# A change to a kernel

A Trainium2 kernel in raw Bass. Each change is traced through the code before it is run; then its result is given, and at the end why.

## The inputs

From the reference program:

~~~python
D_MODEL = 1024
BATCH = 1
SEQ = 256
DEPTH = 2
N_MIXERS = 2
N_MLSTM_LAYERS = (DEPTH + N_MIXERS - 1) // N_MIXERS
N_ATTN_LAYERS = DEPTH // N_MIXERS
MLSTM_HEADS = 4
MLSTM_QK_DIM = D_MODEL // (2 * MLSTM_HEADS)
MLSTM_V_DIM = D_MODEL // MLSTM_HEADS
MLSTM_CHUNK = 128
MLSTM_N_GATES = 4 * MLSTM_HEADS
MLSTM_IN_WIDTH = 2 * MLSTM_HEADS * MLSTM_QK_DIM + 2 * D_MODEL + MLSTM_N_GATES
FGATE_BIAS_LO = 3.0
FGATE_BIAS_HI = 6.0
ATTN_HEAD_DIM = 64
ATTN_Q_HEADS = D_MODEL // ATTN_HEAD_DIM
ATTN_KV_HEADS = 4
ATTN_GROUP = ATTN_Q_HEADS // ATTN_KV_HEADS
WINDOW = 128
ATTN_BLOCK = 128
ATTN_IN_WIDTH = (ATTN_Q_HEADS + 2 * ATTN_KV_HEADS) * ATTN_HEAD_DIM
ROPE_THETA = 10000.0
D_FF = -(-(8 * D_MODEL) // (3 * 256)) * 256
EPS = 1e-6
DEPTH_2 = 1
N_META = 16
BLOCK_Q = 128
RMS_EPS = 1e-6
MLA_HEADS = 16
MLA_Q_RANK = 256
MLA_KV_RANK = 128
MLA_NOPE_DIM = 64
MLA_ROPE_DIM = 32
MLA_V_DIM = 64
MLA_WIDTH = MLA_HEADS * MLA_V_DIM
FOX_HEADS = 16
FOX_HEAD_DIM = 64
def setup_inputs(seed=0):
    out = dict(first_inputs(seed))
    for name, value in second_inputs(seed + 1).items():
        if name != "x":
            out[name + "_2"] = value
    return out
def setup_inputs(seed=0):
    import zlib
    import numpy as np
    out = dict(_drawn_inputs(seed))
    spreads = {}
    factors = {'mlstm_norm_w': 3.129, 'attn_sink': 40.634, 'norm_ffn_w': 3.12}
    for name, (base, spread) in spreads.items():
        noise = np.random.default_rng([zlib.crc32(name.encode()), seed]).standard_normal(out[name].shape)
        drawn = base * np.exp(spread * noise) if base else spread * noise
        out[name] = __import__('jax').numpy.asarray(drawn.astype(out[name].dtype))
    for name, factor in factors.items():
        out[name] = (out[name] * factor).astype(out[name].dtype)
    return out
~~~

## The kernel

This version passes the check below. Parts that the changes do not touch are left out, as marked.

~~~python
from contextlib import ExitStack
import numpy as np
import concourse.bass as bass
from concourse import mybir
from concourse.alu_op_type import AluOpType as ALU
F32 = mybir.dt.float32
F32R = mybir.dt.float32r
I32 = mybir.dt.int32
ACT = mybir.ActivationFunctionType
AX = mybir.AxisListType.X
P = 128
R = 2
S = P * R
M = 16
L = M + S
D = 1024
KT = D // P
# ... lines 18 to 23 left out
NH = 16
FB = 11
TWO_PI = 2.0 * np.pi
C_MQ, C_MK, C_MV, C_MO, C_MOUT = 0, 1, 2, 4, 6
C_FFN = (8, 24)
C_AKV, C_AQ, C_AOUT = 19, 20, 22
C_C0, C_FK, C_FQ, C_FV, C_ZM, C_GA, C_BRM, C_ZF, C_GB, C_BRF, C_OUT = 35, 36, 38, 40, 42, 43, 46, 48, 49, 52, 54
N_CHUNKS = 56
STRIDE = {"zm": 2, "ga": 2, "zf": 3, "gb": 1}
U_GATES, U_DOWN, U_K, U_V, U_Q = 0, (1, 23), 45, 46, 47
# ... lines 34 to 36 left out
for _name, _n in (("norm_mix0", 8), ("norm_mix1", 8), ("norm_ffn0", 8), ("norm_ffn1", 8), ("mlstm_norm", 8),
                  ("pre_norm", 8), ("norm_final", 8), ("q_norm", 2), ("kv_norm", 1), ("b_gate", 4), ("fox_b", 1), ("inv_freq", 1),
# ... lines 39 to 41 left out
N_PC = _at
L0_CONST = 2 * P + H0 * P
L1_CONST = R * S
# ... lines 45 to 50 stand in the diff
RIDERS += [[("fq", 2 * n), ("fq", 2 * n + 1)] for n in range(4)]
RIDERS += token_major("fv", ts=(0, 1, 2)) + token_major("zm", (0,)) + token_major("ga", (0,))
RIDERS += token_major("zm", (1,)) + token_major("ga", (1,)) + token_major("brm") + token_major("zf", (0,)) + token_major("gb") + token_major("zf", (1,))
# ... lines 54 to 78 left out
USE = acc_plan()
# ... lines 80 to 82 left out
ST_TILES = {"x0": 8, "m_out": 8, "f0": 8, "x1": 8, "a_out": 8, "f1": 8, "u": 8, "cqkv": 3, "o_mla": 8, "o_fox": 8, "mixed": 8}
# ... lines 84 to 101 left out
ST = {}
_at = 0
for _name, _n in ST_TILES.items():
    ST[_name] = _at
# ... lines 106 to 108 left out
def two_blocks(nc, w_main, w_side, params, rows, c_l0, c_l1, c_b2, ident_d, x_d, meta_d, pos_d, out_d):
    ctx = ExitStack()
    with ctx:
# ... lines 112 to 115 left out
        bank = [ctx.enter_context(nc.psum_tensor(f"bank{i}", [P, 512], F32)) for i in range(8)]
# ... lines 117 to 127 left out
        x_hi = sb("x_hi", [P, KT, L], F32R)
        x_lo = sb("x_lo", [P, KT, L], F32R)
# ... lines 130 to 133 left out
        stat = sb("stat", [P, 32])
        small = sb("small", [P, 42])
        ffn_nat = sb("ffn_nat", [P, 2, R, 256])
        zero_r = g_hi[:, 512:512 + P]
        arena = sb("arena", [P, 17232])
        def ar(off, *shape):
            n = int(np.prod(shape))
            v = arena[:, off:off + n]
            names = "abcd"[:len(shape)]
            if len(shape) == 1:
                return v
            return v.rearrange(f"p ({' '.join(names)}) -> p {' '.join(names)}", **dict(zip(names[1:], shape[1:])))
        def pcol(name, k=0, n=1):
            return par[:, PC[name] + k:PC[name] + k + n]
# ... lines 148 to 151 left out
        cst_h = g_hi[:, :].rearrange("p (k t) -> p k t", k=3)
        cst_l = g_lo[:, :].rearrange("p (k t) -> p k t", k=3)
        XN = ar(4224, R, D)
# ... lines 155 to 171 left out
        cosT, sinT, a_o = ar(14720, S), ar(14976, S), ar(6272, R, D)
        a_sw, a_tmp, ang = ar(8320, 2, S), ar(8832, 2, S), ar(9344, 3, S)
        pos_i = ar(11648, S).bitcast(I32)
        a_sm, a_pt = ar(10112, 2, R, S), ar(11136, 4, P)
        fkT, fqT, f_v, f_vm = ar(0, 8, L), ar(2176, 8, S), s_raw[:, :, :], ar(6272, D)
        kT, v_m, v_mm = ar(7296, NH, L), ar(11648, R, D), ar(13696, D)
        o_fox, y_mix = ar(7296, R, D), ar(9344, R, D)
        q_h, sm, pt = ar(14720, 2, S), ar(15232, 2, 416), ar(16064, 640)
        b2c, b2k = ar(16704, L + S), ar(15232, L + P)
        c_mask, q_tab, k_tab, k_sum = b2c[:, 0:L], b2c[:, L:], b2k[:, 0:L], b2k[:, L:]
        cn, cqn = ar(7296, 3, KC0), ar(7296 + 3 * KC0, 3, 384)
# ... lines 183 to 189 stand in the diff
        ncum = ffn_flat[0:NH, 512:512 + L]
        cum_hl, cum_sel = g_hi[:, 0:L], g_lo[:, 0:NH]
        r_row = ffn_nat[:, :, :, :].rearrange("p a r n -> p (a r n)")[:, 0:L]
        z_t = ffn_nat[:, :, :, :].rearrange("p a r n -> p a (r n)")
        row_g = ar(6272, D)
# ... lines 195 to 200 left out
        tp_ready, st_hi_ok, st_lo_ok = sem("tp_ready"), sem("st_hi_ok"), sem("st_lo_ok")
        xn_ready = sem("xn_ready")
        h_ready, h_half = sem("h_ready"), sem("h_half")
# ... lines 204 to 206 left out
        hg_ok = sem("hg_ok")
        rs_ok, rb_ps = sem("rs_ok"), sem("rb_ps")
        ss_ok = sem("ss_ok")
        in_landed, meta_landed, c0_landed, c1_landed, c2_landed = (
            sem("in_landed"), sem("meta_landed"), sem("c0_landed"), sem("c1_landed"), sem("c2_landed"))
# ... lines 212 to 227 left out
        k_ok, vz_ok, cum_ok = sem("k_ok"), sem("vz_ok"), sem("cum_ok")
        f_ps, f1_ok, f2_ok, ncum_ok, kpe_ps, kp_ok, kr_ps = (
            sem(n) for n in ("f_ps", "f1_ok", "f2_ok", "ncum_ok", "kpe_ps", "kp_ok", "kr_ps"))
# ... lines 231 to 233 left out
        def _(sp):
# ... lines 235 to 256 left out
            def ffn(layer):
                c0, u0 = C_FFN[layer] + 2, U_DOWN[layer] + 2
# ... lines 259 to 276 left out
            for i, (r, part) in enumerate(OUT_PARTS):
                sp.wait_ge(z_ok, Z_GATED + i + 1)
                sp.dma_start(out_rows[:, r, part], XN[:, r, part]).then_inc(out_landed, 16)
            sp.wait_ge(out_landed, 16 * len(OUT_PARTS))
        @block.gpsimd
        def _(pool):
# ... lines 283 to 290 left out
            for hh in range(H0):
# ... lines 292 to 305 left out
                pool.tensor_scalar(og, og, 1.0, None, ALU.add).then_inc(og1_ok, 1)
            pool.wait_ge(h_ready, 1)
            pool.dma_start(hm[0:M, :], meta_d).then_inc(meta_landed, 16)
            pool.dma_start(a_mask, c_l1.rearrange("p (r s) -> p r s", r=R)).then_inc(c1_landed, 16)
            pool.dma_start(pos_i[:, :], pos_d.to_broadcast([P, S])).then_inc(pos_landed, 16)
            pool.wait_ge(h_ready, 3)
            pool.dma_start(b2c, c_b2[:, 0:L + S]).then_inc(c2_landed, 16)
            pool.dma_start(b2k, c_b2[:, L + S:]).then_inc(c2_landed, 16)
            pool.dma_start(row_g, rows[0]).then_inc(rowg_landed[0], 16)
            pool.memset(v_mm, 0.0).then_inc(vz_ok, 1)
            pool.wait_ge(hg_ok, R)
            pool.memset(f_vm, 0.0).then_inc(vz_ok, 1)
            pool.wait_ge(o_ok, 3 * NH)
            pool.dma_start(row_g, rows[1]).then_inc(rowg_landed[1], 16)
        @block.tensor
        def _(pe):
            def mm3(out, ah, al, bh, bl, first, last):
                pe.matmul(out, ah, bh, start=first, stop=False)
# ... lines 324 to 346 left out
            def part_b(c, key, b, t0, k0=0, k1=KT):
                bank_ = acc_wait(key) if k0 == 0 else acc[USE[key] % 2]
                for k in range(k0, k1):
                    if k % 4 == 0:
                        pe.wait_ge(w_lo_ok, 2 * c + k // 4 + 1)
                    ins = mm3(bank_[:, 0:L - t0], w_hi[:, c % 2, k, b * P:(b + 1) * P], w_lo[:, c % 2, k, b * P:(b + 1) * P],
                              x_hi[:, k, t0:L], x_lo[:, k, t0:L], k == 0, k == KT - 1)
                if k1 == KT:
                    done(ins, key)
# ... lines 356 to 358 left out
            def to_stationary(name, src, sem_, value, meta=None, ks=None):
                if sem_ is not None:
                    pe.wait_ge(sem_, value)
                for k in range(ST_TILES[name]) if ks is None else ks:
                    n = ST[name] + k
                    if n >= 2:
                        pe.wait_ge(st_lo_ok, n if tp_bank(n) is tp_bank(n - 1) else n - 1)
                    b = tp_bank(n)
                    if meta is not None:
                        pe.transpose(b[:, 0:M], meta(k), ident[0:M, 0:M])
                    for r in range(R):
                        ins = pe.transpose(b[:, M + r * P:M + (r + 1) * P], src(r, k), ident[:, :])
                    ins.then_inc(tp_ready, 1)
# ... lines 372 to 384 left out
            def st_wait(name, k=None):
                pe.wait_ge(st_lo_ok, ST[name] + (ST_TILES[name] if k is None else k + 1))
# ... lines 387 to 397 left out
            def rows_ready(value):
                return {0: lambda: pe.wait_ge(xn_ready, value)}
# ... lines 400 to 480 left out
            def ffn(layer, mixer):
                name, c0, u0 = f"ffn{layer}", C_FFN[layer], U_DOWN[layer]
                n0 = USE[(name, 0, 0)]
                def up(f, j, transposes):
                    slot = (c0 + j) % 2
                    for r in range(R):
                        b_ = (n0 + r) % 2
                        pe.wait_ge(acc_free[b_], (n0 + r) // 2 + f)
                        for k in range(KT):
                            if r == 0 and k % 4 == 0:
                                pe.wait_ge(w_lo_ok, 2 * (c0 + f) + k // 4 + 1)
# ... lines 492 to 505 left out
                def down(f, first=False, final=False):
                    pe.wait_ge(g_lo_ok, FB * layer + f + 1)
# ... lines 508 to 532 left out
                for k in range(KT):
# ... lines 534 to 536 left out
                    st_wait(f"f{layer}", k)
# ... lines 538 to 541 left out
                    if k % 4 == 0:
                        pe.wait_ge(w_lo_ok, 2 * c0 + k // 4 + 1)
# ... lines 544 to 557 left out
            streamed("x1", residual_rows, {0: lambda: pe.wait_ge(h_half, 1), 4: lambda: pe.wait_ge(h_ready, 2)},
                     [tiles_a(C_AKV, ("av", r), r, 256, 512) for r in range(R)])
            part_b(C_AKV, ("ak", 0), 0, M)
            pe.wait_ge(rs_ok, 2)
# ... lines 562 to 616 left out
            def tile_c0(i, t):
                return lambda k: part_a(C_C0, ("c0", i), t, k, k + 1, n1=KC0)
            pe.wait_ge(um_lo, 1)
            streamed("u", residual_rows, {0: lambda: pe.wait_ge(h_half, 2), 4: lambda: pe.wait_ge(h_ready, 4)},
                     [tile_c0(0, 2), tile_c0(1, 0)])
            part_a(C_C0, ("c0", 2), 1, 0, KT, n1=KC0)
            pe.wait_ge(ru_ok, 1)
# ... lines 624 to 631 stand in the diff
                ins = pe.transpose(bank[4][0:NH, a:a + n], cn[0:n, t, 448:464], ident[0:n, 0:n])
            ins.then_inc(f_ps, 1)
# ... lines 634 to 645 stand in the diff
                pe.wait_ge(s_lo_ok, U_K + 1)
                sl = U_K % 2
                done(mm3(b[:, 0:L], s_hi[:, sl, p * P:(p + 1) * P], s_lo[:, sl, p * P:(p + 1) * P],
                         cst_h[:, 2, :], cst_l[:, 2, :], True, True), ("uk", p))
# ... lines 650 to 737 left out
            pe.wait_ge(k_ok, 1)
# ... lines 739 to 791 left out
        def _(act):
            def split_main(c, slot):
                for g in range(2):
                    act.wait_ge(w_landed[g], 16 * c + 16)
                    act.activation(w_hi[:, slot, 4 * g:4 * g + 4, :], w_raw[:, g, :, :], ACT.Copy).then_inc(w_hi_ok, 1)
            def split_side(u, after=None):
                act.wait_ge(s_landed[u % 2], 16 * (u // 2 + 1))
                if after is not None:
                    act.wait_ge(acc_ready[USE[after] % 2], USE[after] // 2 + 1)
                act.activation(s_hi[:, u % 2, :], s_raw[:, u % 2, :], ACT.Copy).then_inc(s_hi_ok, 1)
# ... lines 802 to 805 left out
            def freed(ins, key):
                ins.then_inc(acc_free[USE[key] % 2], 1)
                if key in LAST and [key] not in RIDERS and LAST[key] + 2 < N_CHUNKS:
                    split_main(LAST[key] + 2, LAST[key] % 2)
# ... lines 810 to 812 left out
            def split_st(name, hi, scale=None, a=M, ks=None, after=None):
                for k in range(ST_TILES[name]) if ks is None else ks:
                    n = ST[name] + k
                    act.wait_ge(tp_ready, n + 1)
                    if after is not None and k == 0:
                        act.wait_ge(*after)
                    sc = 1.0 if scale is None else scale(k)
                    act.activation(hi(k), tp_bank(n)[:, a:L], ACT.Copy, scale=sc).then_inc(st_hi_ok, 1)
            def sums(name, src, after, value, scratch=XN):
                act.wait_ge(after, value)
                for r in range(R):
                    ins = act.activation(scratch[:, r, :], src[:, r, :], ACT.Square, accum_out=stat[:, r:r + 1])
                ins.then_inc(ss_ok, 1)
            def x_tile(t, a=M):
                return lambda k: t[:, k, a:L]
# ... lines 828 to 835 left out
            def split_half(c, slot, g):
                act.wait_ge(w_landed[g], 16 * c + 16)
                act.activation(w_hi[:, slot, 4 * g:4 * g + 4, :], w_raw[:, g, :, :], ACT.Copy).then_inc(w_hi_ok, 1)
# ... lines 839 to 858 left out
            for b in range(4):
                carry(mkT[:, b, :], ("mk", b), S)
                if b == 1:
# ... lines 862 to 864 left out
                    act.activation(row_b[0:H0, :, :], row_b[0:H0, :, :], ACT.Ln, bias=1.0).then_inc(fe_ok, 1)
            for c in range(2):
                for r in range(R):
                    if c == 0:
                        carry(v_aug[:, r, 0:2, 0:DV], ("mv", c, r))
                        act.wait_ge(kn_ps, r + 1)
                        act.activation(m_kn[:, r, :, :], bank[4][:, :].rearrange("p (a b) -> p a b", a=H0), ACT.Copy).then_inc(kn_ok, 1)
# ... lines 872 to 878 left out
            act.activation(mcol[:, 16:40], bank[5][:, 16:40], ACT.Exp).then_inc(mc_ok, 1)
            def squares(hh):
                act.wait_ge(n_done, 2 * hh + 2)
                for r in range(R):
                    ins = act.activation(m_sq[:, 4 * r + hh, :], XN[:, r, hh * DV:(hh + 1) * DV], ACT.Square,
                                         accum_out=stat[:, 4 * (hh // 2) + 2 * r + hh % 2:4 * (hh // 2) + 2 * r + hh % 2 + 1])
                if hh % 2:
                    ins.then_inc(ss_ok, 1)
            for hh in range(H0):
# ... lines 888 to 890 left out
                act.activation(m_ei[:, :, :], bank[2][:, 0:2 * P], ACT.Exp).then_inc(ei_ok, 1)
# ... lines 892 to 904 left out
                for d in range(2):
# ... lines 906 to 909 left out
                    act.activation(m_c[:, d, :], bank[5][:, 0:VW], ACT.Copy).then_inc(c_ok, 1)
                for r in range(R):
                    n = 4 * hh + 2 * r
                    act.wait_ge(rd_ok, 2 * hh + r + 1)
                    act.activation(XN[:, r, hh * DV:(hh + 1) * DV], n_bank[2 * r][:, 0:DV], ACT.Copy,
                                   scale=small[:, 2:3]).then_inc(hf_ok, 1)
# ... lines 916 to 918 left out
            def mixer_out(name, c, ffn_st, gain):
# ... lines 920 to 923 left out
                scale = lambda k: pcol(gain, k)
# ... lines 925 to 928 left out
            def ffn(layer, after):
                c0, u0, n0 = C_FFN[layer], U_DOWN[layer], USE[(f"ffn{layer}", 0, 0)]
                def gate(f):
                    for r in range(R):
                        act.wait_ge(acc_ready[(n0 + r) % 2], (n0 + r) // 2 + f + 1)
                        act.activation(ffn_nat[:, 0, r, :], acc[(n0 + r) % 2][:, 0:256], ACT.Silu,
                                       scale=stat[:, 24 + r:25 + r]).then_inc(silu_ok, 1)
                def turned(f):
                    act.wait_ge(g_tp, FB * layer + f + 1)
                    act.activation(ffh, bank[2][:, :], ACT.Copy).then_inc(g_hi_ok, 1)
                def block_(f, j, last=False):
                    turned(f - 1)
# ... lines 941 to 946 stand in the diff
                        act.wait_ge(s_landed[slot], 16 * (f + (u0 + s) // 2 + 1))
                        act.activation(s_hi[:, slot, :], s_raw[:, slot, :], ACT.Copy).then_inc(s_hi_ok, 1)
                act.wait_ge(rs_ok, 1 + 2 * layer)
                gate(0)
                split_main(c0 + 2, c0 % 2)
                with act.Fori(0, (FB - 1) // 2 - 1) as i:
                    block_(2 * i + 1, 1)
                    block_(2 * i + 2, 2)
                if layer == 0:
                    act.wait_ge(ang_ok, 1)
                    act.activation(sinT, ang[:, 0, :], ACT.Sin)
                    act.activation(cosT, ang[:, 1, :], ACT.Sin).then_inc(tab_ok, 1)
# ... lines 959 to 971 stand in the diff
                if i >= 2:
                    act.wait_ge(rot_ok, i - 1)
                for q in range(4):
                    ins = act.activation(a_sw[32 * (q ^ 1):32 * (q ^ 1) + 32, i % 2, :], b[32 * q:32 * q + 32, 0:S], ACT.Copy)
                ins.then_inc(sw_ok, 1)
                if key in LAST:
                    split_main(LAST[key] + 2, LAST[key] % 2)
# ... lines 979 to 988 left out
            act.activation(um[0:M, :], hm[0:M, :], ACT.Square, accum_out=stat[0:M, 0:1]).then_inc(ss_ok, 1)
# ... lines 990 to 993 left out
            def exps(n, tiles, s0, sink=None):
                act.wait_ge(nm_ok, n + 1)
                for r in range(R):
                    ins = act.activation(tiles(r), tiles(r), ACT.Exp, bias=small[:, s0 + 2 + r:s0 + 3 + r],
                                         accum_out=small[:, s0 + 4 + r:s0 + 5 + r])
# ... lines 999 to 1001 left out
            for n in range(-1, NH):
# ... lines 1003 to 1005 left out
                if n == 3:
                    act.wait_ge(um_g, 1)
                    act.activation(x_hi[:, :, 0:M], m_tmp, ACT.Copy).then_inc(um_hi, 1)
# ... lines 1009 to 1013 left out
                if n >= 0:
                    act.wait_ge(pt_ps, n + 1)
                    if n:
                        act.wait_ge(o_ps, n)
                    act.activation(a_pt[:, :, :], bank[5][:, :].rearrange("p (a b) -> p a b", a=4), ACT.Copy).then_inc(pt_ok, 1)
# ... lines 1019 to 1063 stand in the diff
                        act.wait_ge(vz_ok, 1)
# ... lines 1065 to 1071 stand in the diff
                    i = ZN[key]
                    if i >= 2:
                        act.wait_ge(z_ok, z_count(i - 2))
                    act.activation(z_t[:, i % 2, :], b[:, :], ACT.Tanh,
                                   scale=half_u[:, key[2]:key[2] + 1]).then_inc(th_ok, 1)
                    if key in LAST and [key] not in RIDERS and LAST[key] + 2 < N_CHUNKS:
                        split_main(LAST[key] + 2, LAST[key] % 2)
                    return
                out = y_mix if key[0] == "ga" else XN
                freed(act.activation(out[:, key[2], key[1] * CH:(key[1] + 1) * CH], b[:, :], ACT.Tanh,
                                     scale=half_u[:, key[2]:key[2] + 1]), key)
# ... lines 1083 to 1085 left out
            def rider(key):
# ... lines 1087 to 1090 left out
                elif kind == "fv":
# ... lines 1092 to 1094 left out
                    if key[2] == 0:
                        act.wait_ge(vz_ok, 2)
# ... lines 1097 to 1108 left out
            def meta_turned(n):
                act.wait_ge(pt_ps, n + 1)
                act.wait_ge(o_ps, n)
                act.activation(pt[:, 384:640], bank[6][:, 0:2 * P], ACT.Copy).then_inc(ptm_ok, 1)
# ... lines 1113 to 1116 left out
            for n in range(2 * NH):
# ... lines 1118 to 1123 left out
                if n in MLA_TURNS:
                    split_st("o_mla", lambda k: y_hi[:, k, :], ks=MLA_TURNS[n])
                if n in FOX_TURNS:
                    split_st("o_fox", lambda k: y_hi[:, k, :], ks=FOX_TURNS[n])
                if keys:
                    rider(keys[-1])
# ... lines 1130 to 1135 stand in the diff
            split_st("o_fox", lambda k: y_hi[:, k, :], ks=(6, 7))
            for i, key in enumerate(TAIL_KEYS):
                if i == len(TAIL_KEYS) - 1:
                    split_st("mixed", x_tile(x_hi), lambda k: 0.5, ks=(0, 1))
                rider(key)
            acc_in(TAIL_KEYS[-1])
            split_both("mixed", lambda k: 0.5, C_OUT + 1, (C_OUT + 1) % 2, first=2)
            for c in range(2):
                for r in range(R):
# ... lines 1145 to 1147 left out
                    ins = act.activation(out_sq, o_fox[:, r, half], ACT.Square,
                                         accum_out=stat[:, 2 + 2 * r + c:3 + 2 * r + c])
                    if c == 1:
                        ins.then_inc(ss_ok, 1)
        @block.vector
        def _(dve):
            def rest_main(c, slot):
                for g in range(2):
                    dve.wait_ge(w_hi_ok, 2 * c + g + 1)
                    dve.tensor_tensor(w_lo[:, slot, 4 * g:4 * g + 4, :], w_raw[:, g, :, :],
                                      w_hi[:, slot, 4 * g:4 * g + 4, :], ALU.subtract).then_inc(w_lo_ok, 1)
            def rest_side(u):
                dve.wait_ge(s_hi_ok, u + 1)
                dve.tensor_tensor(s_lo[:, u % 2, :], s_raw[:, u % 2, :], s_hi[:, u % 2, :], ALU.subtract).then_inc(s_lo_ok, 1)
# ... lines 1162 to 1168 left out
            def rest_st(name, hi, lo, scale=None, a=M, ks=None):
                for k in range(ST_TILES[name]) if ks is None else ks:
                    n = ST[name] + k
                    dve.wait_ge(st_hi_ok, n + 1)
                    src = tp_bank(n)[:, a:L]
                    if scale is None:
                        ins = dve.tensor_tensor(lo(k), src, hi(k), ALU.subtract)
                    else:
                        ins = dve.scalar_tensor_tensor(out=lo(k), in0=src, scalar=scale(k), in1=hi(k),
                                                       op0=ALU.mult, op1=ALU.subtract)
                    ins.then_inc(st_lo_ok, 1)
            def rstd(name, parts, rows=P, first=0):
                i, n = RMS[name], sum(w for w, _ in parts)
                dve.wait_ge(ss_ok, i + 1)
                at = 0
                for w, width in parts:
                    dve.tensor_scalar(stat[0:rows, 8 + at:8 + at + w], stat[0:rows, first + at:first + at + w], 1.0 / width, EPS, ALU.mult, ALU.add)
                    at += w
                x, y, t = stat[0:rows, 8:8 + n], stat[0:rows, 16:16 + n], stat[0:rows, first:first + n]
                dve.drain()
                dve.tensor_scalar(y.bitcast(I32), x.bitcast(I32), -0.5, float(0x5F3759DF), ALU.mult, ALU.add)
                dve.tensor_scalar(x, x, -0.5, None, ALU.mult)
                for step in range(3):
                    dve.drain()
                    dve.tensor_tensor(t, y, y, ALU.mult)
                    dve.drain()
                    dve.tensor_tensor(t, t, x, ALU.mult)
                    dve.drain()
                    dve.scalar_tensor_tensor(out=y if step < 2 else stat[0:rows, 24:24 + n], in0=t, scalar=1.5, in1=y,
                                             op0=ALU.add, op1=ALU.mult)
                dve.drain()
            def root_col(k):
                return stat[:, 24 + k:25 + k]
            def x_tile(t, a=M):
                return lambda k: t[:, k, a:L]
            def rest_second(c, slot):
                dve.wait_ge(w_hi_ok, 2 * c + 2)
                dve.tensor_tensor(w_lo[:, slot, 4:8, :], w_raw[:, 1, :, :], w_hi[:, slot, 4:8, :], ALU.subtract).then_inc(w_lo_ok, 1)
# ... lines 1207 to 1220 left out
            def rest_half(c, slot, g):
                dve.wait_ge(w_hi_ok, 2 * c + g + 1)
                dve.tensor_tensor(w_lo[:, slot, 4 * g:4 * g + 4, :], w_raw[:, g, :, :],
                                  w_hi[:, slot, 4 * g:4 * g + 4, :], ALU.subtract).then_inc(w_lo_ok, 1)
            dve.wait_ge(in_landed, 48)
            rstd("x0", [(R, D)])
            scaled_rows(h).then_inc(xn_ready, 1)
# ... lines 1228 to 1285 left out
            def normed(pair):
# ... lines 1287 to 1295 left out
                ins.then_inc(xn_ready, 1)
            dve.wait_ge(c0_landed, 16)
            dve.wait_ge(mc_ok, 1)
            for hh in range(H0):
# ... lines 1300 to 1317 left out
                for r in range(R):
                    for d in range(2):
# ... lines 1320 to 1329 left out
                        if d == 0:
                            dve.reciprocal(small[:, 2:3], small[:, 1:2]).then_inc(rd_ok, 1)
                        else:
# ... lines 1333 to 1336 left out
                            dve.scalar_tensor_tensor(out=xs, in0=b[:, 0:DV], scalar=small[:, 3:4], in1=xs,
                                                     op0=ALU.mult, op1=ALU.add).then_inc(n_done, 1)
# ... lines 1339 to 1341 left out
            def mixer_out(name, ch, ffn_st, gain):
                for c in range(2):
                    for r in range(R):
# ... lines 1345 to 1347 left out
                        dve.tensor_tensor(hs, hs, b[:, :], ALU.add).then_inc(acc_free[USE[key] % 2], 1)
                        if (c, r) == (1, 1):
                            dve.drain().then_inc(h_ready, 1)
# ... lines 1351 to 1356 left out
                dve.drain().then_inc(rs_ok, 1)
# ... lines 1358 to 1384 left out
            def ffn(layer, after):
                c0, u0, n0 = C_FFN[layer], U_DOWN[layer], USE[(f"ffn{layer}", 0, 0)]
                def product(f):
                    for r in range(R):
                        b_ = (n0 + r) % 2
                        dve.wait_ge(silu_ok, 2 * FB * layer + 2 * f + r + 1)
                        dve.scalar_tensor_tensor(out=ffn_nat[:, 1, r, :], in0=acc[b_][:, 256:512], scalar=root_col(r),
                                                 in1=ffn_nat[:, 0, r, :], op0=ALU.mult, op1=ALU.mult).then_inc(acc_free[b_], 1)
                def turned(f):
                    dve.wait_ge(g_hi_ok, FB * layer + f + 1)
                    dve.tensor_tensor(ffl, bank[2][:, :].rearrange("p (k t) -> p k t", k=2), ffh,
                                      ALU.subtract).then_inc(g_lo_ok, 1)
                def block_(f, j, last=False):
                    turned(f - 1)
# ... lines 1399 to 1404 stand in the diff
                        dve.tensor_tensor(s_lo[:, slot, :], s_raw[:, slot, :], s_hi[:, slot, :],
                                          ALU.subtract).then_inc(s_lo_ok, 1)
                product(0)
                rest_main(c0 + 2, c0 % 2)
                if layer == 0:
                    angles()
                with dve.Fori(0, (FB - 1) // 2 - 1) as i:
                    block_(2 * i + 1, 1)
                    block_(2 * i + 2, 2)
# ... lines 1414 to 1419 stand in the diff
                        hs = h[:, r, cc * CH:(cc + 1) * CH]
                        ins = dve.tensor_tensor(hs, hs, bank[4 + 2 * r + cc][:, :], ALU.add)
# ... lines 1422 to 1431 stand in the diff
                dve.wait_ge(sw_ok, i + 1)
                dve.tensor_tensor(a_tmp[:, i % 2, :], acc[n % 2][:, 0:S], cosT, ALU.mult).then_inc(acc_free[n % 2], 1)
                dve.tensor_tensor(a_sw[:, i % 2, :], a_sw[:, i % 2, :], sinT, ALU.mult)
                dve.drain()
                dve.tensor_tensor(out, a_tmp[:, i % 2, :], a_sw[:, i % 2, :], ALU.add).then_inc(rot_ok, 1)
                after_key(key)
            def x1():
                rest_both("x1", lambda k: pcol("norm_mix1", k), C_AQ, C_AQ % 2, second=False)
                rstd("x1", [(R, D)])
                dve.drain().then_inc(rs_ok, 1)
# ... lines 1442 to 1457 left out
            dve.tensor_scalar(um[0:M, :], hm[0:M, :], stat[0:M, 24:25], None, ALU.mult).then_inc(um_ok, 1)
# ... lines 1459 to 1490 left out
            for n in range(-1, NH + 1):
# ... lines 1492 to 1497 left out
                if n == 3:
                    dve.wait_ge(um_ps, 1)
                    g = pcol("pre_norm", 0, KT)
                    dve.tensor_tensor(m_tmp, bank[6][:, 0:KT * M].rearrange("p (k t) -> p k t", k=KT),
                                      g.rearrange("p (k t) -> p k t", t=1).to_broadcast([P, KT, M]), ALU.mult).then_inc(um_g, 1)
                    dve.tensor_tensor(gain_u, g, pcol("norm_final", 0, KT), ALU.mult)
                    dve.wait_ge(um_hi, 1)
                    dve.tensor_tensor(x_lo[:, :, 0:M], m_tmp, x_hi[:, :, 0:M], ALU.subtract).then_inc(um_lo, 1)
                if n in AOUT_SPLITS:
                    rest_half(C_AOUT, C_AOUT % 2, AOUT_SPLITS.index(n))
# ... lines 1508 to 1510 left out
                    j = AQ_RIDERS.index(n)
                    rotated(6 + j, ("aq", 4 + j), aqT[:, 4 + j, :])
# ... lines 1513 to 1541 stand in the diff
            dve.drain()
            def keys_scaled(b):
                bk = acc_in(("fk", b))
                dve.tensor_tensor(fkT[:, b, :], bk[:, 0:L], r_row, ALU.mult).then_inc(acc_free[USE[("fk", b)] % 2], 1)
            def queries_scaled(b):
# ... lines 1547 to 1586 stand in the diff
                    dve.wait_ge(sc_ps, A2 + n - 1)
                dve.tensor_tensor(q_h[:, n % 2, :], b[:, 0:S], q_tab, ALU.mult).then_inc(acc_free[USE[("uq", n)] % 2], 1)
            def gate_rows():
                dve.tensor_copy(cum_hl[0:NH, :], ncum)
                dve.tensor_tensor(cum_sel, ident[:, 0:NH], ident[:, 64:64 + NH], ALU.add)
                dve.drain()
                dve.tensor_tensor(cum_hl[64:64 + NH, :], ncum, cum_hl[0:NH, :], ALU.subtract).then_inc(cum_ok, 1)
            def gate(key):
# ... lines 1595 to 1618 left out
                else:
                    dve.drain()
                    dve.tensor_tensor(y, y, g, ALU.add).then_inc(z_ok, 1)
# ... lines 1622 to 1625 left out
                       lambda r: b[:, 0:M + P] if r == 0 else b[:, M + P:416],
                       lambda r: c_mask[:, P:L] if r == 0 else c_mask)
            def head_out(n):
# ... lines 1629 to 1634 stand in the diff
                if n + 1 < 2 * NH:
# ... lines 1636 to 1642 stand in the diff
                    take[keys[0][0]](keys[0][1])
                if n:
                    head_out(n - 1)
                dve.wait_ge(pt_ps, A2 + n + 1)
                dve.tensor_copy(pt[:, 0:384], bank[5][:, 0:384]).then_inc(pt_ok, 1)
                if n in MLA_TURNS:
                    rest_st("o_mla", lambda k: y_hi[:, k, :], lambda k: y_lo[:, k, :], ks=MLA_TURNS[n])
# ... lines 1650 to 1653 left out
                elif keys:
                    gate(keys[-1])
                    after_key(keys[-1])
                for c, g in HALVES.get(n, ()):
# ... lines 1658 to 1663 stand in the diff
                out = o_fox[:, r, CH:D]
                dve.scalar_tensor_tensor(out=out, in0=z_t[:, r, :], scalar=half_u[:, r:r + 1], in1=out, op0=ALU.mult,
                                         op1=ALU.mult).then_inc(z_ok, 1)
            rest_half(C_BRF + 1, (C_BRF + 1) % 2, 0)
            rest_st("o_fox", lambda k: y_hi[:, k, :], lambda k: y_lo[:, k, :], ks=(4, 5))
            rest_half(C_BRF + 1, (C_BRF + 1) % 2, 1)
# ... lines 1670 to 1677 left out
            for c in range(2):
                half = slice(c * CH, (c + 1) * CH)
                for r in range(R):
# ... lines 1681 to 1685 left out
                    dve.wait_ge(ss_ok, RMS[f"post{r}"] + 1)
# ... lines 1687 to 1689 left out
                    for rr, part in OUT_PARTS:
                        if rr == r:
                            dve.scalar_tensor_tensor(out=XN[:, r, part], in0=XN[:, r, part], scalar=root_col(0),
                                                     in1=h[:, r, part], op0=ALU.mult, op1=ALU.add).then_inc(z_ok, 1)
def k_tiles(w):
    return w.reshape(-1, P, w.shape[1]).transpose(1, 0, 2)
def main_chunks(i):
# ... lines 1697 to 1719 left out
    cq, ckv, kpe, zm, fq, fk, fv, fl, zf, ga, gb = seg
# ... lines 1721 to 1765 left out
def constants():
# ... lines 1767 to 1778 left out
    k_tab = np.zeros((P, L))
# ... lines 1780 to 1804 left out
~~~

## The check

Each version is built for the chip and then run in the instruction-level simulator with its race detector on. The run must end, and the outputs must be finite and agree with the reference within bounds. A version can fail by a data race, a semaphore race, a deadlock, NaN or inf, wrong values, a read of memory that it has not written, or a refusal by the build. The simulator fills memory that was never written with NaN and refuses most reads of bytes that still belong to an earlier tile. The race detector takes semaphore waits and drains, with what follows from them, as order. Queue order serves between TensorE's matmuls and transposes, except in the row-tile case below; on another engine it does not order a compute instruction's write after an earlier compute instruction's read, whatever the distance. It also counts as data races, when nothing orders them, two engines on one PSUM bank and 32-partition quadrant, reads included; two matmuls from different row tiles of one tiling mode into one bank and quadrant; and two Pool instructions in which different Q7 cores both read or both write the same 16 partitions, the cores being counted from each operand's start partition. A wait on an engine's compute instruction covers its earlier compute instructions. Most reads of SBUF or PSUM bytes last written under another tensor's name are refused, padding included.

## Change 1, to the kernel above

~~~diff
--- before.py
+++ after.py
@@ -45,6 +45,8 @@
 B2_CONST = L + S + L + P
 KC0 = 464
 FK_EARLY = 4
+EARLY = (1,)
+LOGS_AT = 2
 def token_major(name, cs=(0, 1), ts=(0, 1)):
     return [[(name, c, t)] for c in cs for t in ts]
 RIDERS = [[("fk", b), ("fk", b + 1)] for b in range(FK_EARLY, 8, 2)]
@@ -183,7 +185,7 @@
         out_sq = ar(11648, CH)
         hm, um, m_tmp = ar(11904, D), ar(12928, D), ar(3328, KT, M)
         sq = ar(11648, R, D)
-        gain_u, scale_u, half_u = pcol("norm_mix0", 0, KT), small[:, 32:34], small[:, 34:36]
+        gain_u, scale_u, half_u, fin_u = pcol("norm_mix0", 0, KT), small[:, 32:34], small[:, 34:36], small[:, 36:38]
         kp, f_row = ar(2560, L), ar(2832, 4, L)
         o_mla = XN
         ffn_flat = ffn_nat[:, :, :, :].rearrange("p a r n -> p (a r n)")
@@ -624,8 +626,7 @@
             for r in range(R):
                 ins = pe.transpose(bank[6][:, r * P:(r + 1) * P], scale_u[:, r:r + 1].to_broadcast([P, P]), ident[:, :])
             ins.then_inc(ru_ps, 1)
-            for b in range(2):
-                part_b(C_FK, ("fk", b), b, 0)
+            part_b(C_FK, ("fk", 0), 0, 0)
             evacuated(("c0", 1), ("c0", 2))
             pe.wait_ge(c2_landed, 32)
             for t, a, n in ((0, 0, M), (1, M, P), (2, M + P, P)):
@@ -634,12 +635,17 @@
             for t, a, n in ((0, 0, M), (1, M, P), (2, M + P, P)):
                 ins = pe.transpose(bank[5][0:64, a:a + n], cn[0:n, t, 384:448], ident[0:n, 0:n])
             ins.then_inc(kpe_ps, 1)
-            for b in range(2, FK_EARLY):
-                part_b(C_FK, ("fk", b), b, 0)
-            to_stationary("cqkv", lambda r, k: cqn[:, 1 + r, k * P:(k + 1) * P], xn_ready, 4,
-                          meta=lambda k: cqn[0:M, 0, k * P:(k + 1) * P])
+            part_b(C_FK, ("fk", 1), 1, 0)
             pe.wait_ge(kp_ok, 1)
             pe.matmul(bank[6][:, 0:L], k_sum[0:64, :], kp[0:64, :], start=True, stop=True).then_inc(kr_ps, 1)
+            part_b(C_FK, ("fk", 2), 2, 0)
+            def cqkv_turn(*ks):
+                to_stationary("cqkv", lambda r, k: cqn[:, 1 + r, k * P:(k + 1) * P], xn_ready, 4,
+                              meta=lambda k: cqn[0:M, 0, k * P:(k + 1) * P], ks=ks)
+            cqkv_turn(0, 1)
+            part_b(C_FK, ("fk", 3), 3, 0, 0, KT // 2)
+            cqkv_turn(2)
+            part_b(C_FK, ("fk", 3), 3, 0, KT // 2, KT)
             st_wait("cqkv")
             for p in range(8):
                 b = acc_wait(("uk", p))
@@ -941,6 +947,8 @@
                     gate(f)
                     if not last:
                         split_main(c0 + f + 2, (c0 + j) % 2)
+                    elif layer in EARLY:
+                        split_half(c0 + FB + 1, c0 % 2, 0)
                     for s in range(2):
                         slot = (u0 + s) % 2
                         act.wait_ge(s_used, u0 + 2 * f + s - 2)
@@ -959,13 +967,13 @@
                 block_(FB - 2, 1)
                 block_(FB - 1, 2, last=True)
                 turned(FB - 1)
+                if layer in EARLY:
+                    split_half(c0 + FB + 1, c0 % 2, 1)
                 after()
-                if layer == 1:
-                    split_main(c0 + FB + 1, (c0 + 2) % 2)
-            def next_sides(layer):
+            def next_sides(layer, sides=(0, 1)):
                 u = U_DOWN[layer] + 2 * FB
                 act.wait_ge(s_used, u - 1)
-                for s in range(2):
+                for s in sides:
                     split_side(u + s)
             def swapped(i, key):
                 b = acc_in(key)
@@ -1019,45 +1027,47 @@
             split_both("a_out", None, C_AOUT + 1, (C_AOUT + 1) % 2)
             mixer_out("aout", C_AOUT, "f1", "norm_ffn1")
             def u_():
-                split_st("u", x_tile(x_hi), lambda k: gain_u[:, k:k + 1])
-                sums("fin", h, h_ready, 4, scratch=sq)
+                def square(row, r, col):
+                    return act.activation(sq[:, r, :], row, ACT.Square, accum_out=stat[:, col:col + 1])
+                gains = lambda k: gain_u[:, k:k + 1]
+                split_st("u", x_tile(x_hi), gains, ks=range(4))
+                act.wait_ge(h_ready, 4)
+                square(h[:, 0, :], 0, 0)
+                split_st("u", x_tile(x_hi), gains, ks=(4,))
+                square(h[:, 1, :], 1, 1).then_inc(ss_ok, 1)
+                split_st("u", x_tile(x_hi), gains, ks=(5,))
+                next_sides(1, (0,))
+                split_st("u", x_tile(x_hi), gains, ks=(6,))
                 act.drain()
-                for r in range(R):
-                    act.wait_ge(hg_ok, r + 1)
-                    if r == 0:
-                        act.wait_ge(rs_ok, 4)
-                    ins = act.activation(sq[:, r, :], XN[:, r, :], ACT.Square, accum_out=stat[:, r:r + 1])
-                ins.then_inc(ss_ok, 1)
+                act.wait_ge(hg_ok, R)
+                square(XN[:, 0, :], 0, 2)
+                split_st("u", x_tile(x_hi), gains, ks=(7,))
+                square(XN[:, 1, :], 1, 3).then_inc(ss_ok, 1)
                 carry(cn[:, 0, :], ("c0", 0), KC0)
+                next_sides(1, (1,))
             ffn(1, u_)
             act.wait_ge(ru_ok, 1)
             for i in (1, 2):
                 carry(cn[:, i, :], ("c0", i), KC0, scale=scale_u[:, i - 1:i])
-                if i == 1:
-                    next_sides(1)
-            act.wait_ge(rs_ok, 5)
             act.drain()
             for i in range(3):
                 act.activation(cqn[:, i, 0:256], cn[:, i, 0:256], ACT.Square, accum_out=stat[:, i:i + 1])
                 ins = act.activation(cqn[:, i, 256:384], cn[:, i, 256:384], ACT.Square, accum_out=stat[:, 3 + i:4 + i])
             ins.then_inc(ss_ok, 1)
-            split_main(C_C0 + 2, C_C0 % 2)
+            act.activation(stat[:, 31:32], stat[:, 31:32], ACT.Exp, scale=0.0)
+            split_main(C_FK + 1, (C_FK + 1) % 2)
+            act.wait_ge(kr_ps, 1)
+            for a in range(0, NH, 4):
+                act.activation(kT[64:P, a:a + 4, :], bank[6][64:P, 0:L].rearrange("p (a l) -> p a l", a=1)
+                               .to_broadcast([64, 4, L]), ACT.Copy)
             split_st("cqkv", x_tile(cst_h, 0), lambda k: pcol("q_norm", k), a=0)
-            act.wait_ge(kr_ps, 1)
             for p in range(0, 8):
                 if USE[("uk", p)] % 2 == 0:
                     b = acc_in(("uk", p))
                     act.activation(kT[0:64, 2 * p, :], b[0:64, 0:L], ACT.Copy)
-                    freed(act.activation(kT[0:64, 2 * p + 1, :], b[64:P, 0:L], ACT.Copy), ("uk", p))
-                    a = 4 * (p // 2)
-                    ins = act.activation(kT[64:P, a:a + 4, :], bank[6][64:P, 0:L].rearrange("p (a l) -> p a l", a=1)
-                                         .to_broadcast([64, 4, L]), ACT.Copy)
-            ins.then_inc(k_ok, 1)
-            split_side(U_Q, after=("uk", 7))
-            act.wait_ge(f1_ok, 1)
-            act.activation(f_row[0:NH, 2, :], f_row[0:NH, 1, :], ACT.Exp, scale=-1.0)
-            act.drain()
-            act.activation(f_row[0:NH, 2, :], f_row[0:NH, 2, :], ACT.Ln, bias=1.0).then_inc(f2_ok, 1)
+                    ins = act.activation(kT[0:64, 2 * p + 1, :], b[64:P, 0:L], ACT.Copy)
+                    freed(ins, ("uk", p))
+            act.drain().then_inc(k_ok, 1)
             for i, t in enumerate((2, 0, 1)):
                 for cc in range(2):
                     if t == 2:
@@ -1065,7 +1075,14 @@
                         carry(v_mm[0:M, cc * CH:(cc + 1) * CH], ("uv", i, cc), rows=M)
                     else:
                         carry(v_m[:, t, cc * CH:(cc + 1) * CH], ("uv", i, cc))
+                if i == 0:
+                    split_side(U_Q, after=("uk", 7))
             split_side(U_Q + 1, after=("uv", 2, 1))
+            def forget_logs():
+                act.wait_ge(f1_ok, 1)
+                act.activation(f_row[0:NH, 2, :], f_row[0:NH, 1, :], ACT.Exp, scale=-1.0)
+                act.drain()
+                act.activation(f_row[0:NH, 2, :], f_row[0:NH, 2, :], ACT.Ln, bias=1.0).then_inc(f2_ok, 1)
             def gate_in(key):
                 b = acc_in(key)
                 if key in ZN:
@@ -1130,6 +1147,8 @@
                 turn_halves(n)
                 if n in (1, 5):
                     split_side(U_Q + 2 + n // 4, after=("uq", 3 + n // 4 * 4))
+                if n == LOGS_AT:
+                    forget_logs()
             split_half(C_BRF + 1, (C_BRF + 1) % 2, 0)
             split_st("o_fox", lambda k: y_hi[:, k, :], ks=(4, 5))
             split_half(C_BRF + 1, (C_BRF + 1) % 2, 1)
@@ -1399,6 +1418,8 @@
                     product(f)
                     if not last:
                         rest_main(c0 + f + 2, (c0 + j) % 2)
+                    elif layer in EARLY:
+                        rest_half(c0 + FB + 1, c0 % 2, 0)
                     for s in range(2):
                         slot = (u0 + s) % 2
                         dve.wait_ge(s_hi_ok, u0 + 2 * f + s + 1)
@@ -1414,6 +1435,8 @@
                 block_(FB - 2, 1)
                 block_(FB - 1, 2, last=True)
                 turned(FB - 1)
+                if layer in EARLY:
+                    rest_half(c0 + FB + 1, c0 % 2, 1)
                 for cc in range(2):
                     dve.wait_ge(s_used, u0 + 2 * FB - 2 + cc)
                     for r in range(R):
@@ -1422,10 +1445,8 @@
                     ins.then_inc(h_ready if cc else h_half, 1)
                 dve.drain()
                 after()
-                if layer == 1:
-                    rest_main(c0 + FB + 1, (c0 + 2) % 2)
-            def next_sides(layer):
-                for s in range(2):
+            def next_sides(layer, sides=(0, 1)):
+                for s in sides:
                     rest_side(U_DOWN[layer] + 2 * FB + s)
             def rotated(i, key, out):
                 n = USE[key]
@@ -1513,29 +1534,27 @@
             rest_both("a_out", None, C_AOUT + 1, (C_AOUT + 1) % 2)
             mixer_out("aout", C_AOUT, "f1", "norm_ffn1")
             def u_():
-                rest_st("u", x_tile(x_hi), x_tile(x_lo), lambda k: gain_u[:, k:k + 1], ks=range(4))
+                gains = lambda k: gain_u[:, k:k + 1]
+                rest_st("u", x_tile(x_hi), x_tile(x_lo), gains, ks=range(4))
                 dve.wait_ge(rowg_landed[0], 16)
                 for r in range(R):
                     dve.tensor_tensor(XN[:, r, :], h[:, r, :], row_g, ALU.mult).then_inc(hg_ok, 1)
-                    rest_st("u", x_tile(x_hi), x_tile(x_lo), lambda k: gain_u[:, k:k + 1], ks=range(4 + 2 * r, 6 + 2 * r))
+                    rest_st("u", x_tile(x_hi), x_tile(x_lo), gains, ks=(4 + r,))
+                next_sides(1, (0,))
+                rest_st("u", x_tile(x_hi), x_tile(x_lo), gains, ks=(6, 7))
                 rstd("fin", [(R, D)])
-                dve.tensor_copy(scale_u, stat[:, 24:26])
+                dve.tensor_copy(fin_u, stat[:, 24:26])
                 dve.tensor_tensor(half_u, stat[:, 24:26], stat[:, 24:26], ALU.mult)
-                dve.drain().then_inc(rs_ok, 1)
+                dve.drain()
                 dve.wait_ge(ss_ok, RMS["u"] + 1)
-                dve.tensor_tensor(stat[:, 0:R], stat[:, 0:R], half_u, ALU.mult)
-                dve.drain()
-                rstd("u", [(R, D)])
-                dve.tensor_copy(stat[:, 0:R], scale_u)
-                dve.drain()
-                dve.tensor_tensor(scale_u, scale_u, stat[:, 24:26], ALU.mult)
+                dve.tensor_tensor(stat[:, 2:4], stat[:, 2:4], half_u, ALU.mult)
+                dve.drain()
+                rstd("u", [(R, D)], first=2)
+                dve.tensor_tensor(scale_u, fin_u, stat[:, 24:26], ALU.mult)
                 dve.drain()
                 dve.tensor_scalar(half_u, scale_u, 0.5, None, ALU.mult).then_inc(ru_ok, 1)
+                next_sides(1, (1,))
             ffn(1, u_)
-            for r in range(R):
-                dve.tensor_scalar(h[:, r, :], XN[:, r, :], stat[:, r:r + 1], None, ALU.mult)
-            dve.drain().then_inc(rs_ok, 1)
-            next_sides(1)
             dve.memset(r_row[:, 0:M], 1.0)
             dve.wait_ge(ru_ps, 1)
             dve.tensor_copy(r_row[:, M:L], bank[6][:, 0:S])
@@ -1547,40 +1566,42 @@
                 bk = acc_in(("fq", b))
                 dve.scalar_tensor_tensor(out=fqT[:, b, :], in0=bk[:, 0:S], scalar=HD ** -0.5, in1=r_row[:, M:L],
                                          op0=ALU.mult, op1=ALU.mult).then_inc(acc_free[USE[("fq", b)] % 2], 1)
-            for b in range(2):
-                keys_scaled(b)
+            keys_scaled(0)
+            dve.wait_ge(kpe_ps, 1)
+            dve.wait_ge(c2_landed, 32)
+            dve.tensor_tensor(kp[0:64, :], bank[5][0:64, 0:L], k_tab[0:64, :], ALU.mult).then_inc(kp_ok, 1)
             rstd("cqkv", [(3, 256), (3, 128)])
             for i in range(3):
                 dve.tensor_scalar(cqn[:, i, 0:256], cn[:, i, 0:256], root_col(i), None, ALU.mult)
                 ins = dve.tensor_scalar(cqn[:, i, 256:384], cn[:, i, 256:384], root_col(3 + i), None, ALU.mult)
             ins.then_inc(xn_ready, 1)
+            keys_scaled(1)
+            rest_half(C_FK + 1, (C_FK + 1) % 2, 0)
+            keys_scaled(2)
+            rest_st("cqkv", x_tile(cst_h, 0), x_tile(cst_l, 0), lambda k: pcol("q_norm", k), a=0)
             dve.wait_ge(f_ps, 1)
             fr = [f_row[0:NH, i, :] for i in range(4)]
             dve.tensor_scalar(fr[0], bank[4][0:NH, 0:L], par[0:NH, PC["fox_b"]:PC["fox_b"] + 1], None, ALU.add)
+            keys_scaled(3)
             dve.drain()
             dve.scalar_tensor_tensor(out=fr[1], in0=fr[0], scalar=-1.0, in1=fr[0], op0=ALU.mult, op1=ALU.max).then_inc(f1_ok, 1)
-            dve.memset(fr[3], 1.0)
-            dve.wait_ge(kpe_ps, 1)
-            dve.wait_ge(c2_landed, 32)
-            dve.tensor_tensor(kp[0:64, :], bank[5][0:64, 0:L], k_tab[0:64, :], ALU.mult).then_inc(kp_ok, 1)
-            for b in range(2, FK_EARLY):
-                keys_scaled(b)
-            rest_st("cqkv", x_tile(cst_h, 0), x_tile(cst_l, 0), lambda k: pcol("q_norm", k), a=0)
             for p in range(8):
                 if USE[("uk", p)] % 2 == 1:
                     b = acc_in(("uk", p))
                     dve.tensor_copy(kT[0:64, 2 * p, :], b[0:64, 0:L])
                     dve.tensor_copy(kT[0:64, 2 * p + 1, :], b[64:P, 0:L]).then_inc(acc_free[USE[("uk", p)] % 2], 1)
             rest_side(U_Q)
-            rest_main(C_C0 + 2, C_C0 % 2)
-            dve.wait_ge(f2_ok, 1)
-            dve.drain()
-            dve.scalar_tensor_tensor(out=fr[1], in0=fr[0], scalar=0.0, in1=fr[2], op0=ALU.min, op1=ALU.subtract)
-            dve.drain()
-            dve.tensor_tensor_scan(fr[2], fr[3], fr[1], 0.0, ALU.mult, ALU.add)
-            dve.drain()
-            dve.tensor_scalar(ncum, fr[2], -1.0, None, ALU.mult).then_inc(ncum_ok, 1)
-            rest_side(U_Q + 1)
+            rest_half(C_FK + 1, (C_FK + 1) % 2, 1)
+            def forget_sums():
+                dve.memset(fr[3], 1.0)
+                dve.wait_ge(f2_ok, 1)
+                dve.drain()
+                dve.scalar_tensor_tensor(out=fr[1], in0=fr[0], scalar=0.0, in1=fr[2], op0=ALU.min, op1=ALU.subtract)
+                dve.drain()
+                dve.tensor_tensor_scan(fr[2], fr[3], fr[1], 0.0, ALU.mult, ALU.add)
+                dve.drain()
+                dve.tensor_scalar(ncum, fr[2], -1.0, None, ALU.mult)
+                dve.drain()
             def query(n):
                 b = acc_in(("uq", n))
                 if n >= 2:
@@ -1629,6 +1650,7 @@
                 attended(A2 + n, (o_mla if n < NH else o_fox)[:, :, n % NH * HD:(n % NH + 1) * HD])
             for n in range(3):
                 query(n)
+            rest_side(U_Q + 1)
             head_masked(0)
             for n in range(2 * NH):
                 keys = RIDERS[n]
@@ -1636,7 +1658,8 @@
                     head_masked(n + 1)
                 if n + 3 < NH:
                     query(n + 3)
-                if n + 3 == NH - 1:
+                if n == LOGS_AT + 2:
+                    forget_sums()
                     gate_rows()
                 take = {"fk": keys_scaled, "fq": queries_scaled}
                 if len(keys) == 2:
@@ -1658,6 +1681,10 @@
                     rest_half(c, c % 2, g)
                 if n in (1, 5):
                     rest_side(U_Q + 2 + n // 4)
+                if n == 0:
+                    for r in range(R):
+                        dve.tensor_scalar(h[:, r, :], XN[:, r, :], fin_u[:, r:r + 1], None, ALU.mult)
+                    dve.drain()
             head_out(2 * NH - 1)
             dve.drain()
             for r in range(R):
~~~

### Trace

1. The hunks, in diff order.
   - Constants: `EARLY`, `LOGS_AT = 2`.
   - Views: `fin_u` = `small[:, 36:38]`.
   - PE: fk blocks 0 to 3 are interleaved with the gate and key transposes, the `kr_ps` matmul (bank 6) and cqkv turns (0, 1), (2).
   - ACT ffn: chunk `c0 + FB + 1` is split in halves for layer 1; `next_sides` takes `sides`.
   - ACT after ffn: `u_` interleaves squares into stat 0 to 3; a dummy `Exp` on `stat[:, 31:32]`; kT rows 64 to 127 are copied before the uk blocks; `forget_logs` moves to the end of head 2.
   - DVE ffn: matching `rest_half` calls and `sides`.
   - DVE after ffn: `rstd("u", first=2)`; `kp_ok` comes earlier; the scan becomes `forget_sums`, without `ncum_ok`.
   - DVE heads: `rest_side(U_Q + 1)` follows three queries; `forget_sums(); gate_rows()` run at n == 4 instead of `gate_rows()` at n == 12; the scaling of h moves to head 0.

2. `small` is `[P, 42]`, so 36:38 is in bounds. `fin_u` is written by `dve.tensor_copy(fin_u, stat[:, 24:26])` before its readers, with drains between. Other users of these two columns, if any, would stand in omitted lines.

3. Does the half split of the early chunk reuse a live slot? For layer 1, c0 = 26 and FB = 11, so the chunk is 37 and the slot is 26 % 2 = 0. Chunk 37 would have parity 1 on that count. `C_FFN = (8, 24)` and `ffn` takes `C_FFN[layer]` without the +2 on ACT, so c0 = 24 there, the chunk is 36, and the slot 0 agrees. The old `(c0 + 2) % 2` is also 0. The last gate/up chunk in slot 0 is c0 + 10 = 34, and `gate(f)` for f = 10 waits for both acc results before the first half is overwritten. This closes.

4. Are the squares in `u_` ordered? fin uses stat 0 and 1, then `ss_ok`; u uses stat 2 and 3, then `ss_ok` again. DVE's `rstd("fin", [(R, D)])` touches 0:2, 8:10, 16:18 and 24:26. It does not touch 2:4 while ACT writes them. The following `dve.wait_ge(ss_ok, RMS["u"] + 1)` comes before the multiply on 2:4. `act.drain()` precedes the second use of `sq`. This closes.

5. Side units: U_DOWN[1] + 22 = 45 and 46. ACT splits 45 after u tile 5, and DVE's `rest_side(45)` comes after tile 5. ACT splits 46 at the end, and DVE follows after `ru_ok`. Neither waits on the other in a cycle.

6. PE order: fk 0, the transposes, `kpe_ps`, fk 1, wait `kp_ok`. DVE: `keys_scaled(0)`, then `kp` with `kp_ok`, then the norm, then `keys_scaled(1)`. fk 2 needs the bank of fk 0, already freed. ACT waits for `kr_ps` before splitting cqkv tiles, and the PE issues `kr_ps` ahead of those tiles. fk 3 in two halves keeps `k == 0` as start and `KT - 1` as stop; the cqkv transposes between go to tp banks. No cycle is visible.

7. Is `stat[:, 31:32]` written before the dummy Exp? The largest printed `rstd` writes 24:30. Lines that could write column 31 are left out, such as the stat setup and the mLSTM norm. This remains an unresolved risk of NaN or an unwritten read.

8. `ncum_ok` loses its only printed increment. `gate_rows` itself does not wait on it, and the new drain covers the DVE read. Any PE or ACT waiter would stand in omitted lines, so no failure is claimed.

9. What does `gate_rows` overwrite at n = 4? `cum_hl, cum_sel = g_hi[:, 0:L], g_lo[:, 0:NH]`, with L = 272. The low-rank operand is `cst_h = g_hi[:, :].rearrange("p (k t) -> p k t", k=3)`, filled by `split_st("cqkv", x_tile(cst_h, 0), ...)`. Its k = 0 plane begins at column 0 and covers the same 272 columns. That plane is the first of two query latent tiles (q_norm has 2 columns; uk uses plane 2). `cum_sel` overlays the first 16 columns of plane 0 of `cst_l`.

10. Are query products still pending then? DVE runs `query(0..2)` before the loop, then `query(n + 3)` in trip n. Trip 0 consumes uq 3; trip 4 consumes uq 7; trip 12 consumes uq 15. In the old code `gate_rows` ran at n + 3 == NH - 1, n = 12, just after `acc_in(("uq", 15))`, so every query matmul had finished. At n = 4 only uq 0 to 7 are covered. Unit U_Q + 3 is split at n = 5, `after=("uq", 7)`, so its heads 12 to 15 certainly come later.

11. Could the PE have finished uq 8 to 15 ahead? There are two acc banks, freed by the `acc_free` increment in `query`; query 8 runs at n = 5. The later products cannot all have run. The exact uq matmul lines are omitted, but the query latent has no other printed home.

12. Is the overwrite ordered against them? `dve.tensor_copy(cum_hl[0:NH, :], ncum)` writes g_hi partitions 0 to 15. Before it, DVE waits for `acc_in(("uq", 7))` and `f2_ok`. The latter comes from ACT after head 2. Neither covers uq 8, which the PE may issue once its bank is free. Products ordered after the write would read forget-gate sums as queries and give wrong values.

13. The moved scaling of h at n = 0 reads XN before `head_out(0)` writes `o_mla = XN` in trip 1; a `dve.drain()` stands between. `rest_side(U_Q + 1)` after the three queries serves heads 4 to 7. Both close.

14. Weighing: column 31 and `ncum_ok` rest on unseen lines. The early `gate_rows` rests on printed views and counts. It removes the cover of uq 15 and leaves query matmuls behind a DVE write of their operand; the wrong values would show only at the end. The forecast is a data race on g_hi and g_lo.

Verdict before the run: it fails with a data race (chance of passing: 7 in 100).

### Result

The version failed with a data race.

~~~text
RaceCondition: Single-core race (core 0)
WRITE(arena) without proper synchronization with prior op READ(arena) which is Activation instruction #473, but this WRITE is only synchronized with Activation instructions through #471.
Prior Instruction I-5806 : ACT Activation out=[dt.float32@arena_set+8944:[[17232, 128], [1, 128]], dt.float32@stat_set+3:[[32, 128], [1, 1]]] in=[dt.float32@arena_set+7552:[[17232, 128], [1, 128]], 0, 1, 0] func=ActivationFunctionType.Square 
Current Instruction I-5817 : ACT Activation wait:S[kr_ps]>=1 out=[dt.float32@arena_set+1110144:[[17232, 64], [1, 1088]]] in=[dt.float32@bank6_set+32768:[[512, 64], [0, 4], [1, 272]], 0, 1, 0] func=ActivationFunctionType.Copy 
~~~

## Trying a fix

READ #473 squares cn[:, 0, 256:384] (7296 + 256 = 7552) into cqn at 8944. The WRITE at 1110144 = 64 * 17232 + 7296 is the moved kT[64:P, 0:4] copy, synchronized only through #471. kT spans 7296 to 11648, over both cn and cqn. The change waits only for kr_ps, which now precedes cqn's scaling and turns, so a drain would still let ACT destroy them. The copies belong after split_st("cqkv"): its last tp_ready follows every turn, the DVE scaling and all squares. Same slip twice: gate_rows at n == 4 overwrites plane 0 before uq 8 to 15 (step 12), so it returns to n == 12; fqT blocks 2 and 3, taken at n == 3, cover f_row 0, so forget_sums must come first: LOGS_AT = 1.

~~~diff
--- before.py
+++ after.py
@@ -47,5 +47,5 @@
 FK_EARLY = 4
 EARLY = (1,)
-LOGS_AT = 2
+LOGS_AT = 1
 def token_major(name, cs=(0, 1), ts=(0, 1)):
     return [[(name, c, t)] for c in cs for t in ts]
@@ -1057,9 +1057,9 @@
             act.activation(stat[:, 31:32], stat[:, 31:32], ACT.Exp, scale=0.0)
             split_main(C_FK + 1, (C_FK + 1) % 2)
+            split_st("cqkv", x_tile(cst_h, 0), lambda k: pcol("q_norm", k), a=0)
             act.wait_ge(kr_ps, 1)
             for a in range(0, NH, 4):
                 act.activation(kT[64:P, a:a + 4, :], bank[6][64:P, 0:L].rearrange("p (a l) -> p a l", a=1)
                                .to_broadcast([64, 4, L]), ACT.Copy)
-            split_st("cqkv", x_tile(cst_h, 0), lambda k: pcol("q_norm", k), a=0)
             for p in range(0, 8):
                 if USE[("uk", p)] % 2 == 0:
@@ -1661,4 +1661,5 @@
                 if n == LOGS_AT + 2:
                     forget_sums()
+                if n + 3 == NH - 1:
                     gate_rows()
                 take = {"fk": keys_scaled, "fq": queries_scaled}
~~~

The last cqkv tp_ready orders all uses of cn and cqn before the kT copies, and bank 6 likely stays untouched until k_ok. The sums read f_row before fqT covers it, ncum then sits in columns 512 to 783 until n == 12, and gate_rows again follows uq 15. Remaining risks are a left-out waiter on ncum_ok, a left-out user of small 36:38 or stat 31, and another ordering gap later in the heads. Chance of passing: 72 in 100.

The patched version passed the check.

The pass confirms the three hunks together; the patched version was not run on a chip, and neither the `gate_rows` nor the `LOGS_AT` hunk was tested alone. It cures the fault: cn and cqn are used up before the kT copies. It gives up the overlap of those copies with the norm and the turns, and the early `gate_rows`; the logs move one head earlier. That bank 6 stays untouched was a guess at left-out lines.

## Why change 1 failed

The deciding rule is the checker's, given with the check: queue order on ACT does not order a write after an earlier read. Before the change, the `tp_ready` waits of `split_st("cqkv", ...)` stood ahead of the copies.

The ScalarE queue is strict FIFO by the Trainium skill's PSUM page, so the named pair alone may be harmless; the unordered DVE and PE reads make wrong values likely on a chip, not run.

The trace in hindsight. The outcome was reached by a wrong cause: step 14 names g_hi and g_lo, while the message names the arena.

Step 1 lists the early kT copies and step 6 passes `kr_ps`, but neither places kT over cn; "No cycle is visible" answers only deadlock.

Step 3 is false in "so the chunk is 37": 26 + 11 + 1 is 38, parity 0. Its later 36 is right.

The pass leaves step 7's `stat[:, 31:32]` and step 8's removed `ncum_ok` increment without a failure in the simulator.

Steps 9 to 12 name a second fault resting partly on left-out uq lines. The patched version lacks it, with `gate_rows()` back under `if n + 3 == NH - 1`. Whether it fails alone was not run, nor was the overlap of fqT with f_row at n == 3, which no step looks at.

To carry over. When a change moves a write ahead of a wait, or moves the signal behind a remaining wait earlier, compute the write's range and list every view that overlaps it whose readers or writers that wait used to cover, the same engine's reads included.
